# A change to a kernel

A Trainium2 kernel in raw Bass. Each change is traced through the code before it is run; then its result is given, and at the end why.

## The inputs

From the reference program:

~~~python
D_MODEL = 1024
BATCH = 1
SEQ = 512
DEPTH = 1
MEM_LEN = 256
FOX_HEADS = 8
FOX_HEAD_DIM = 64
DSA_HEADS = 8
DSA_HEAD_DIM = 64
IDX_HEADS = 8
IDX_DIM = 64
MEM_HEADS = 4
MEM_HEAD_DIM = 128
BRANCH_WIDTH = 512
N_BRANCHES = 3
D_FF = 2816
ROPE_THETA = 10000.0
Q_BLOCK = 128
TOPK_MAX = 256
EPS = 1e-6
SPLIT_SIZES = (
    BRANCH_WIDTH, BRANCH_WIDTH, BRANCH_WIDTH,
    FOX_HEADS,
    BRANCH_WIDTH, DSA_HEAD_DIM, DSA_HEAD_DIM,
    IDX_HEADS * IDX_DIM, IDX_DIM, IDX_HEADS,
    BRANCH_WIDTH,
    N_BRANCHES * D_MODEL,
)
SPLIT_POINTS = tuple(int(v) for v in np.cumsum(SPLIT_SIZES)[:-1])
D_IN = int(sum(SPLIT_SIZES))
D_MIX = D_MODEL
C_CONV = D_MIX // 2
C_POOL = D_MIX - C_CONV
CONV_HEADS = 8
CONV_WIDTH = 31
POOL_WINDOWS = (2, 4, 8, 16)
N_POOL_GROUPS = len(POOL_WINDOWS)
POOL_GROUP = C_POOL // N_POOL_GROUPS
D_IN_2 = 2 * C_CONV + C_POOL
D_FF_2 = ((8 * D_MODEL // 3 + 255) // 256) * 256
RMS_EPS = 1e-6
LN_EPS = 1e-5
_drawn_inputs = setup_inputs
def setup_inputs(seed=0):
    out = dict(first_inputs(seed))
    for name, value in second_inputs(seed + 1).items():
        if name != "x":
            out[name + "_2"] = value
    return out
def setup_inputs(seed=0):
    import zlib
    import numpy as np
    out = dict(_drawn_inputs(seed))
    spreads = {}
    factors = {'ffn1_norm': 4.72,
     'mix_norm': 4.511,
     'mem_norm': 8.0,
     'fox_q_norm': 8.0,
     'fox_k_norm': 8.0,
     'dsa_q_norm': 8.0,
     'dsa_k_norm': 8.0,
     'mem_q_norm': 8.0,
     'mem_k_norm': 8.0,
     'ffn2_norm': 6.614,
     'b_in_2': 38.186,
     'b_dw_2': 20.163,
     'ln_g_2': 84.683,
     'ln_b_2': 200.0,
     'g_mix_2': 8.0,
     's_pool_2': 8.0,
     'g_ffn_2': 8.0}
    for name, (base, spread) in spreads.items():
        noise = np.random.default_rng([zlib.crc32(name.encode()), seed]).standard_normal(out[name].shape)
        drawn = base * np.exp(spread * noise) if base else spread * noise
        out[name] = __import__('jax').numpy.asarray(drawn.astype(out[name].dtype))
    for name, factor in factors.items():
        out[name] = (out[name] * factor).astype(out[name].dtype)
    return out
~~~

## The kernel

This version passes the check below. Parts that the changes do not touch are left out, as marked.

~~~python
from contextlib import ExitStack
import numpy as np
import concourse.bass as bass
from concourse import mybir
ALU = mybir.AluOpType
ACT = mybir.ActivationFunctionType
F32 = mybir.dt.float32
F32R = mybir.dt.float32r
I32 = mybir.dt.int32
P = 128
D = 1024
S = 512
MEM = 256
DK = D // P
BW = 512
BK = BW // P
HEADS = 8
HD = 64
MHEADS = 4
FF = 2816
FC = FF // P
QB = S // P
TOPK = min(256, S // 4)
TAPS = 31
WINDOWS = (2, 4, 8, 16)
PADW = WINDOWS[-1]
EPS = 1e-6
LN_EPS = 1e-5
MASKED = -1.0e30
TAKEN = -3.0e38
TURN_RAD = float(2 * np.pi)
TURN_PARTS = (6.28125, 0.0019378662109375, -2.562999725341797e-06, 3.968374517882012e-09)
ROUNDER = 1.5 * 2.0 ** 23
PI_BELOW = 3.1415925
RING = 4
LEAD = 2
IN_STEPS = (["ik"] + ["fq"] * 4 + ["fk"] * 4 + ["iq", "mq", "iq", "dq"] + ["fv", "km", "vm", "dq"] * 3
            + ["fv", "km", "vm", "dk", "mq", "iq", "mq", "mq", "iq"])
GATES = 3 * DK
# ... lines 40 to 42 left out
U_IN = U_DN1 + N_DN
U_BR = U_IN + N_IN
U_WO = U_BR + N_BR
# ... lines 46 to 51 left out
UNITS = U_DN3 + N_DN
STACK = 4
BLOCK = P // STACK
STACKED = (1, 2, 3)
CONV_BLOCKS = len(STACKED) * STACK
TAP_GROUPS = (TAPS + STACK) // STACK
VEC_COLS = {}
# ... lines 59 to 64 left out
NV = sum(n for _, n in VEC_COLS.values())
IN2_STEPS = ["a", "s"] * 4 + ["p"] * 4
WINDOW_OF = (3, 2, 1, 0)
CONV_AFTER = {6: 1, 8: 2, 9: 3}
FIRST_GROUP = {1: 2, 2: 0, 3: 0}
DVE_TAPS = {0: TAPS, 1: STACK * FIRST_GROUP[1] - 1}
STEP_TAPS = {"a": 5, "s": 5, "p": 0}
ITEMS = ([("idx", h, q, (q + 1) * P) for q in range(1, QB) for h in range(HEADS)]
# ... lines 73 to 75 left out
N_IDX = sum(it[0] == "idx" for it in ITEMS)
PAIRS, IDX_PAIRS = len(ITEMS) // 2, N_IDX // 2
TURN_LAG, WEIGH_LAG = 1, 2
ROUNDS = TOPK // 8
FLUSH = 3
FILLS = ([14, 14, 20] + [{"idx": 12, "fox": 10, "dsa": 10, "mem": 8}[ITEMS[2 * p][0]] for p in range(PAIRS)]
         + [0] * WEIGH_LAG)
GATE_MM = 3 * DK
POOL_HALF = [(k, m) for ks, ms in (((7, 6), (2, 3, 6, 7)), ((5, 4), (2, 3, 6, 7)), ((7, 6, 5, 4), (4, 5)),
                                   ((7, 6, 5, 4), (0, 1))) for k in ks for m in ms]
def gate_steps():
    done, out = 0, []
    for n, k in enumerate(FILLS):
        done += k
        while len(out) < GATES and done >= GATE_MM * (len(out) + 1):
            out.append(n - FLUSH)
    return out + [PAIRS + WEIGH_LAG - 1] * (GATES - len(out))
GATE_STEP = gate_steps()
LAST_READ = [next(n for n in range(len(FILLS)) if sum(FILLS[:n + 1]) >= GATE_MM * (GATES - 1) + 3 * k + 3) - FLUSH
             for k in range(DK)]
def build(nc, T):
    ctx = ExitStack()
    with ctx:
        base = [16512]
        def at(name, shape, dt, offset=None):
            size = int(np.prod(shape[1:])) * 4
            if offset is None:
                offset = base[0]
                base[0] += size + (-size) % 32
            return nc.alloc_sbuf_tensor_at(name, shape, dt, offset=offset)
# ... lines 106 to 149 left out
        ident = at("identity", [P, P], F32)
        ones = at("ones", [P, P], F32)
        bd = at("ones_by_head", [P, P], F32)
        cmask = at("causal_mask", [P, S], F32)
        rstd = at("token_factor", [P, S], F32)
# ... lines 155 to 163 left out
        eps = at("epsilons", [P, 4], F32)
# ... lines 165 to 167 left out
        root = at("token_root", [P, 2, QB], F32)
        t_at = base[0]
        tiles = [at(f"tile{i}", [P, S], F32) for i in range(9)]
# ... lines 171 to 173 left out
        def v(name, c=0):
            o = VEC_COLS[name][0] + c
            return vec[:, o:o + 1]
        def gate_slot(g):
            if g < 15:
                return gates_own[:, g, :]
            if g < 19:
                return gates_late[:, g - 15, :]
            return gates_last[:, g - 19, :] if g < 23 else gates_end[:, 0, :]
# ... lines 183 to 192 left out
        out_t = at("out_t", [P, DK, S], F32, x_at)
        sel_at = [None, 0, 2 * P, 5 * P]
        bank = [ctx.enter_context(nc.psum_tensor(f"bank{i}", [P, S], F32)) for i in range(8)]
        sems = {}
        def sem(name):
            if name not in sems:
                sems[name] = ctx.enter_context(nc.semaphore(name))
            return sems[name]
        raw_loaded = [sem(f"raw_loaded{i}") for i in range(RING)]
        high_done, low_done, unit_done = sem("high_done"), sem("low_done"), sem("unit_done")
# ... lines 203 to 210 left out
        NORM = ("fq", "fk", "dk", "dq", "mq", "km")
        ROPE = ("iq", "ik", "dq", "dk")
        TURN = ("fv", "vm", "ik", "dk")
        INPUTS = ("ffn1", "mix", "ffn2", "mix2", "ffn3", "final")
        NORMS = ("ffn1", "mix", "mem", "ffn2", "mix2", "ln", "ffn3", "final")
        def fed(name, m):
            return INPUTS.index(name) * DK + m + 1
        def added(name, m):
            return fed(name, m) - DK
        def squares(name):
            return (INPUTS.index(name) + 1) * (POOL_SQUARES - 1) + (DK - 1) * (name not in ("ffn1", "mix"))
        def nth(name):
            return NORMS.index(name) + 1
        def upto_step(steps, kinds, j):
            return sum(k in kinds for k in steps[:j + 1])
        def chunk_of(steps, j):
            return steps[:j].count(steps[j])
        def tokens(kind):
            return MEM if kind in ("km", "vm") else S
        def heads(kind):
            return 1 if kind in ("mq", "km") else 2
        def chunk_id(n):
            kind, hd = ITEMS[n][:2]
            return {"fox": hd // 2, "dsa": 4 + hd // 2, "mem": 8 + hd}[kind]
        heads_bank = bank[7]
        norm_banks = bank[2:4]
        def ends_chunk(p):
            return IDX_PAIRS <= p < PAIRS and (p == PAIRS - 1 or chunk_id(2 * p) != chunk_id(2 * p + 2))
        def chunk_home(c):
            return (fq, dq, mq)[c // 4][:, c % 4, :]
        def chunk_parts(c):
            return (och[:, c - 8, :], ocl[:, c - 8, :]) if c >= 8 else (xh[:, c, :], xl[:, c, :])
        SPLITS = {}
        for c in range(8):
            SPLITS.setdefault(LAST_READ[c] + 1, []).append(c)
        for c in range(8, 12):
            end = max(p for p in range(IDX_PAIRS, PAIRS) if chunk_id(2 * p) == c) + WEIGH_LAG
            SPLITS.setdefault(max(end, LAST_READ[DK - 1] + 2), []).append(c)
        LAST = max(SPLITS) + 1
        POOL_SQUARES = 5
        MEM_STEP = 0
        SEARCH0 = HEADS // 2
        def gate_unit(g):
            return U_IN + len(IN_STEPS) + g
        def gates_at(n):
            return [g for g in range(GATES) if GATE_STEP[g] + 1 == n]
        def stacked_part(c, b, s):
            return stacked[s * BLOCK:(s + 1) * BLOCK, STACK * (c - 1) + b, TAPS - s:TAPS - s + S]
        def glu_part(c, b):
            return glu[b * BLOCK:(b + 1) * BLOCK, c, TAPS - 1:]
        block = ctx.enter_context(nc.Block())
        @block.sync
        def _(sp):
            sp.dma_start(raw[:, 0, :], T["weights"][0]).then_inc(raw_loaded[0], 16)
            sp.dma_start(vec[:, :], T["vectors"]).then_inc(sem("vectors_loaded"), 16)
            for c in range(4):
                sp.dma_start(h[:, 2 * c:2 * c + 2, :], T["x_t"][:, 2 * c:2 * c + 2, :]).then_inc(sem(f"x_loaded{c}"), 16)
                if c == 0:
                    sp.dma_start(raw[:, 1, :], T["weights"][1]).then_inc(raw_loaded[1], 16)
            for dst, src in ((ident, "identity"), (ones, "ones"), (bd, "ones_by_head"),
                             (cmask, "causal_mask")):
                sp.dma_start(dst[:, :], T[src]).then_inc(sem("constants_loaded"), 16)
            for u in range(2, RING):
                sp.dma_start(raw[:, u, :], T["weights"][u]).then_inc(raw_loaded[u], 16)
            sp.dma_start(pos[:, :], T["positions"]).then_inc(sem("positions_loaded"), 16)
            def weights(first, end):
                with sp.Fori(first, end) as i:
                    for s in range(RING):
                        sp.wait_ge(unit_done, i * RING + (s - RING + 1))
                        sp.dma_start(raw[:, s, :], T["weights"][bass.ds(i * RING + s, 1)].rearrange("a p n -> p (a n)")
                                     ).then_inc(raw_loaded[s], 16)
            weights(1, U_IN2 // RING)
            for u in range(U_IN2 // RING * RING, U_WO2 // RING * RING + 2 * RING):
                sp.wait_ge(unit_done, u - RING + 1)
                sp.dma_start(raw[:, u % RING, :], T["weights"][u]).then_inc(raw_loaded[u % RING], 16)
                for c in STACKED:
                    if u == U_IN2 + 2 * c + 6:
                        sp.wait_ge(sem("glu_done"), c + 1)
                        for b in range(STACK // 2):
                            for s in range(STACK):
                                sp.dma_start(stacked_part(c, b, s), glu_part(c, b)).then_inc(sem(f"stacked_low{c}"), 16)
            weights(U_WO2 // RING + 2, UNITS // RING)
            for m in range(DK):
                sp.wait_ge(sem("out_ready"), m + 1)
                sp.dma_start(T["out_t"][:, m, :], out_t[:, m, :]).then_inc(sem("out_stored"), 16)
            sp.wait_ge(sem("out_stored"), 16 * DK)
        @block.gpsimd
        def _(pool):
            def low_part(u, i=None):
                pool.wait_ge(high_done, u + 1 if i is None else i * RING + (u + 1))
                pool.tensor_tensor(wl[:, u % RING, :], raw[:, u % RING, :], wh[:, u % RING, :].bitcast(F32),
                                   ALU.subtract).then_inc(low_done, 1)
            def low_parts(first, end):
                start, stop = -(-first // RING), end // RING
                for u in range(first, start * RING):
                    low_part(u)
                with pool.Fori(start, stop) as i:
                    for s in range(RING):
                        low_part(s, i)
                for u in range(stop * RING, end):
                    low_part(u)
            added_up = [0]
            def add_square(total, square):
                pool.tensor_tensor(total, total, square, ALU.add).then_inc(sem("squares_added"), 1)
                added_up[0] += 1
                pool.wait_ge(sem("squares_added"), added_up[0])
            def add_squares(name):
                for m in range(1, POOL_SQUARES):
                    pool.wait_ge(sem("input_square"), fed(name, m))
                    add_square(tiles[0][:, :], tiles[m][:, :])
            low_part(0)
            low_part(1)
            add_squares("ffn1")
            low_parts(2, U_IN + 2)
            add_squares("mix")
            for j in range(2, len(IN_STEPS) + 2):
                low_part(U_IN + j)
                m = j - MEM_STEP - 4
                if 1 <= m < DK:
                    pool.wait_ge(sem("mem_square"), m + 1)
                    add_square(mem_in[:, 0, :], mem_in[:, m, :])
                i = j - 2
                if IN_STEPS[i] in NORM:
                    k, n = upto_step(IN_STEPS, NORM, i), tokens(IN_STEPS[i])
                    pool.wait_ge(sem("in_square_high"), k)
                    pool.tensor_tensor(sq_low[k % 2][:, 0:n], sq_in[k % 2][:, 0:n], sq_high[k % 2][:, 0:n].bitcast(F32),
                                       ALU.subtract).then_inc(sem("in_square_low"), 1)
            for g in range(GATES):
                low_part(gate_unit(g) + 2)
                pool.wait_ge(sem("gates_out"), g + 1)
                pool.tensor_tensor(gate_slot(g), gate_slot(g), rstd[:, :], ALU.mult).then_inc(sem("gates_scaled"), 1)
            low_parts(U_BR + 2, U_GU2 + 2)
            add_squares("ffn2")
            low_parts(U_GU2 + 2, U_IN2 + 2)
            add_squares("mix2")
            low_parts(U_IN2 + 2, U_GU3 + 2)
            add_squares("ffn3")
            low_parts(U_GU3 + 2, UNITS)
            add_squares("final")
        @block.tensor
        def _(pe):
            def products(out, u, k, rh, rl, start, stop):
                w = slice(k * P, (k + 1) * P)
                pe.matmul(out, wh[:, u % RING, w], rh, start=start, stop=False)
                pe.matmul(out, wl[:, u % RING, w], rh, start=False, stop=False)
                return pe.matmul(out, wh[:, u % RING, w], rl, start=False, stop=stop)
            def project(u, out, rh, rl, low_at, n=S):
                pe.wait_ge(low_done, low_at)
                for k in range(DK):
                    mm = products(out, u, k, rh[:, k, 0:n], rl[:, k, 0:n], k == 0, k == DK - 1)
                mm.then_inc(unit_done, 1)
            def spread_unit(u, rh, rl, low_at, first=(), held=(None,)):
                pe.wait_ge(low_done, low_at)
                for m in first or range(DK):
                    if first and m == held[0]:
                        pe.wait_ge(sem(held[1]), held[2])
                    mm = products(bank[m][:, :], u, m, rh, rl, bool(first), False)
                mm.then_inc(unit_done, 1)
            def spread_last(name, u, first, second):
                pe.wait_ge(low_done, u + 2)
                for m in range(DK):
                    mm = products(bank[m][:, :], u, m, *first, False, False)
                    if m == DK - 1:
                        mm.then_inc(unit_done, 1)
                    mm = products(bank[m][:, :], u + 1, m, *second, False, True)
                    mm.then_inc(sem(f"{name}_gathered") if m < DK - 1 else unit_done, 1)
            def pair_start(name, u0, out0, out1):
                for k in range(DK + 3):
                    for unit, out, c in ((u0, out0, k), (u0 + 1, out1, k - 3)):
# ... lines 380 to 383 left out
                        if unit == u0:
                            pe.wait_ge(sem("input_low"), fed(name, c))
                            if c == 0 and name != "ffn1":
                                pe.wait_ge(sem("residual_added"), added(name, 1))
                        mm = products(out, unit, c, xh[:, c, :], xl[:, c, :], c == 0, c == DK - 1)
                        if c == DK - 1:
                            mm.then_inc(unit_done, 1)
                sums(name)
            def sums(name):
                if name == "ffn1":
                    pe.wait_ge(sem("constants_loaded"), 16 * 4)
                pe.wait_ge(sem("squares_totalled"), (INPUTS.index(name) + 1) * (DK - POOL_SQUARES))
                for b in range(QB):
                    mm = pe.matmul(bank[4][:, b:b + 1], tiles[0][:, b * P:(b + 1) * P], ones[:, 0:1],
                                   start=True, stop=True)
                mm.then_inc(sem("norm_sum"), 1)
            def spread_factor(name):
                pe.wait_ge(sem("norm_inverse"), nth(name))
                for b in range(QB):
                    mm = pe.matmul(bank[5][:, b * P:(b + 1) * P], root[:, 1, b:b + 1].to_broadcast([P, P]),
                                   ident[:, :], start=True, stop=True)
                mm.then_inc(sem("norm_spread"), 1)
            def gate_up(name, feed, u0):
                pair_start(feed, u0, bank[0][:, :], bank[1][:, :])
                spread_factor(feed)
                project(u0 + 2, bank[2][:, :], xh, xl, u0 + 3)
                project(u0 + 3, bank[3][:, :], xh, xl, u0 + 4)
                with pe.Fori(1, FC // 2) as i:
                    for c in range(2):
                        pe.wait_ge(sem(f"{name}_banks"), i * 2 + (c - 1))
                        for g in range(2):
                            project(u0 + 2 * c + g, bank[2 * c + g][:, :], xh, xl, i * 4 + (u0 + 2 * c + g + 1))
            def down(name, feed, u0):
                pe.wait_ge(sem(f"{feed}_factor"), 1)
                pe.wait_ge(sem(f"{name}_split"), 3)
                for f in range(2):
                    spread_unit(u0 + f, hh[:, f, :], hl[:, f, :], u0 + f + 1, first=(4, 5, 6, 7, 0, 1, 2, 3) if f == 0 else (), held=(0, f"{name}_banks", FC))
                pe.wait_ge(sem(f"{name}_split"), FC)
                with pe.Fori(0, (FC - 6) // 4) as i:
                    for c in range(4):
                        f = bass.ds(i * 4 + (c + 2), 1)
                        spread_unit(u0 + 2 + c, hh[:, f, :].rearrange("p a n -> p (a n)"),
                                    hl[:, f, :].rearrange("p a n -> p (a n)"), i * 4 + (u0 + c + 3))
                pe.wait_ge(sem(f"{name}_split"), FC + 1)
                for f in range(FC - 4, FC - 2):
                    spread_unit(u0 + f, hh[:, f, :], hl[:, f, :], u0 + f + 1)
                spread_last(name, u0 + FC - 2, (hh[:, FC - 2, :], hl[:, FC - 2, :]), (hh[:, FC - 1, :], hl[:, FC - 1, :]))
# ... lines 431 to 482 left out
                        pe.wait_ge(sem("squares_added"), squares("mix") + DK - 1)
# ... lines 484 to 486 left out
                        mm.then_inc(sem("norm_sum"), 1)
# ... lines 488 to 492 left out
                        mm.then_inc(sem("norm_spread"), 1)
# ... lines 494 to 516 left out
            def fill(n):
                for _ in range(n):
                    next(filler, None)
            stepped(fill)
            def score_operands(n):
                kind, hd, q, ext = ITEMS[n]
                lo = HD * (hd % 2)
                if kind == "mem":
                    return mq[:, hd, q * P:(q + 1) * P], km[:, hd, 0:MEM]
                a = {"idx": iq, "fox": fq, "dsa": dq}[kind]
                left = a[lo:lo + HD, hd // 2, q * P:(q + 1) * P]
                right = (fk[lo:lo + HD, hd // 2, 0:ext] if kind == "fox"
                         else (ki if kind == "idx" else kd)[lo:lo + HD, 0:ext])
                return left, right
# ... lines 531 to 552 left out
            def turn(p):
                for n in (2 * p, 2 * p + 1):
                    s = n - N_IDX
                    pe.wait_ge(sem("probs"), s + 1)
                    if s >= 2:
                        pe.wait_ge(sem("turned_out"), s - 1)
                    for b in range(ITEMS[n][3] // P):
                        mm = pe.transpose(bank[5 + s % 2][:, b * P:(b + 1) * P], soft[n % 4][:, b * P:(b + 1) * P],
                                          ident[:, :])
                    mm.then_inc(sem("turned"), 1)
            def weigh_block(n, b):
                kind, hd, q, ext = ITEMS[n]
                lo, hi = (0, P) if kind == "mem" else (HD * (hd % 2), HD * (hd % 2) + HD)
                val = {"fox": lambda: fv[:, b, hd * HD:(hd + 1) * HD], "dsa": lambda: dv[:, b, :],
                       "mem": lambda: vm[:, b, hd * P:(hd + 1) * P]}[kind]()
                mm = pe.matmul(heads_bank[lo:hi, q * P:(q + 1) * P], val, probs_t[n % 2][:, b * P:(b + 1) * P],
                               start=(b == 0), stop=(b == ext // P - 1))
                if b == ext // P - 1:
                    mm.then_inc(sem("weighed"), 1)
# ... lines 572 to 648 left out
            def pool_map(i):
                if i == 0:
                    pe.wait_ge(sem("pool_weights_loaded"), 16)
                pe.wait_ge(sem("pooled"), i + 1)
                if i == 1:
                    pe.wait_ge(sem("taps_summed"), 2)
                if i >= 2:
                    pe.wait_ge(sem("pool_out"), i - 1)
                pe.matmul(maps[i % 2][:, :], wpool[:, WINDOW_OF[i], :], pooled[i][:, :], start=True, stop=True
                          ).then_inc(sem("pool_mapped"), 1)
            def ln_sums():
                pe.wait_ge(sem("taps_summed"), 2)
                pe.wait_ge(sem("taps_merged"), 1)
                pe.wait_ge(sem("conv_done"), 2)
                pe.wait_ge(sem("in2_taken"), len(IN2_STEPS) - 2)
                for c in range(4):
                    mm = pe.matmul(bank[0][:, :], ones[:, :], conv[:, c, :], start=(c == 0), stop=(c == 3))
                mm.then_inc(sem("ln_summed"), 1)
            def pool_half(first, end):
                for b in range(first, end):
# ... lines 669 to 678 left out
                    if b % DK == DK - 1:
                        mm.then_inc(unit_done, 1)
            pair_start("mix2", U_IN2, proj[0][:, :], proj[1][:, :])
            for j in range(2, len(IN2_STEPS)):
# ... lines 683 to 692 left out
            ln_sums()
            pe.wait_ge(sem("in2_taken"), len(IN2_STEPS))
            pool_half(0, 4)
            pool_map(2)
# ... lines 697 to 699 left out
            for b in range(QB):
                mm = pe.matmul(bank[1][:, b:b + 1], ln_sq[0][:, b * P:(b + 1) * P], ones[:, 0:1],
                               start=True, stop=True)
            mm.then_inc(sem("norm_sum"), 1)
            pool_half(DK, DK + 5)
            pe.wait_ge(sem("norm_inverse"), nth("ln"))
            for b in range(QB):
                mm = pe.matmul(bank[0][:, b * P:(b + 1) * P], root[:, 1, b:b + 1].to_broadcast([P, P]),
                               ident[:, :], start=True, stop=True)
            mm.then_inc(sem("norm_spread"), 1)
            pool_half(DK + 5, 4 * DK)
            for c in range(2):
                pe.wait_ge(sem("mixed_low"), 4 + c + 1)
                spread_unit(U_WO2 + 4 + c, wo2_high[:, c, :], wo2_low[:, c, :], U_WO2 + 4 + c + 1)
            pe.wait_ge(sem("mixed_low"), DK)
            spread_last("wo2", U_WO2 + 6, (wo2_high[:, 2, :], wo2_low[:, 2, :]), (wo2_high[:, 3, :], wo2_low[:, 3, :]))
            gate_up("g3", "ffn3", U_GU3)
            down("g3", "ffn3", U_DN3)
            pe.wait_ge(sem("residual_added"), added("final", 4))
            sums("final")
            pe.wait_ge(sem("residual_added"), added("final", 5))
            spread_factor("final")
        @block.scalar
        def _(act):
            def high(u, i=None):
                wait, trip = (lambda c: c) if i is None else (lambda c: i * 4 + c), u // RING + 1
                act.wait_ge(raw_loaded[u % RING], 16 * trip if i is None else i * 16 + 16 * trip)
                if u >= RING or i is not None:
                    act.wait_ge(unit_done, wait(u - RING + 1))
                act.copy(wh[:, u % RING, :], raw[:, u % RING, :]).then_inc(high_done, 1)
            def after(u, i=None):
                if u + LEAD < UNITS:
                    high(u + LEAD, i=i)
            def feed_chunk(name, gain, m):
                if gain:
                    act.activation(xh[:, m, :], h[:, m, :], ACT.Copy, scale=v(gain, m)).then_inc(sem("input_high"), 1)
                act.activation(tiles[m][:, :], h[:, m, :], ACT.Square).then_inc(sem("input_square"), 1)
            def feed_root(name, src, n=QB, count=D, bias=0):
                act.wait_ge(sem("norm_sum"), nth(name))
                act.activation(root[:, 0, 0:n], src[:, 0:n], ACT.Sqrt, bias=eps[:, bias:bias + 1], scale=1.0 / count
                               ).then_inc(sem("norm_root"), 1)
            def feed(name, gain, u_last):
                after(u_last)
                for m in range(DK):
                    act.wait_ge(sem("residual_added"), added(name, m))
                    feed_chunk(name, gain, m)
            def take_gates(n):
                for g in gates_at(n):
                    after(gate_unit(g))
                    act.wait_ge(unit_done, gate_unit(g) + 1)
                    act.copy(gate_slot(g), bank[g % 2][:, :]).then_inc(sem("gates_out"), 1)
            def stepped():
                n_steps = len(IN_STEPS)
                for j in range(n_steps + FLUSH):
# ... lines 754 to 768 left out
                    if 0 <= i < n_steps and IN_STEPS[i] in NORM:
# ... lines 770 to 772 left out
                        act.activation(norm_banks[k % 2][:, 0:n], norm_banks[k % 2][:, 0:n], ACT.Sqrt, bias=eps[:, 0:1],
                                       scale=float(heads(kind)) / P).then_inc(sem("in_rooted"), 1)
                    if j == 2:
                        act.wait_ge(sem("forget_in"), 1)
                        act.activation(forget[:, 1], forget[:, 0], ACT.Abs).then_inc(sem("act_own"), 1)
                        act.wait_ge(sem("act_own"), 2)
                        act.activation(forget[:, 1], forget[:, 1], ACT.Exp, scale=-1.0).then_inc(sem("act_own"), 1)
                        act.wait_ge(sem("act_own"), 3)
# ... lines 781 to 813 left out
            def gate_up(name, feed_name, u0):
                def pair(i):
                    for c in range(2):
                        after(u0 + 2 * c, i)
                        if c == 0 and i is None:
                            feed_root(feed_name, bank[4])
                            after(u0 + 1)
                        one = (0 if i is None else i * 2) + (c + 1)
                        act.wait_ge(sem(f"{name}_gate"), one)
                        act.activation(tiles[c][:, :], tiles[c][:, :], ACT.Silu).then_inc(sem(f"{name}_silu"), 1)
                        if c or i is not None:
                            after(u0 + 2 * c + 1, i)
                        act.wait_ge(sem(f"{name}_act"), one)
                        f = bass.ds(i * 2 + c, 1) if i is not None else slice(c, c + 1)
                        act.copy(hh[:, f, :].rearrange("p a n -> p (a n)"), tiles[2 + c][:, :]
                                 ).then_inc(sem(f"{name}_high"), 1)
                pair(None)
                with act.Fori(1, FC // 2) as i:
                    pair(i)
            def rotary_tables():
                act.wait_ge(sem("angles"), 1)
                act.activation(turns[:, :], ang[:, :], ACT.Abs).then_inc(sem("act_own"), 1)
                act.activation(sin[:, :], ang[:, :], ACT.Sin).then_inc(sem("sine"), 1)
                act.wait_ge(sem("act_own"), 1)
                act.activation(cos[:, :], turns[:, :], ACT.Sin, bias=eps[:, 2:3], scale=-1.0
                               ).then_inc(sem("sine"), 1)
            def down(u0, loads=(), between=None):
                for f in range(2):
                    after(u0 + f)
                if between:
                    between()
                with act.Fori(0, (FC - 6) // 4) as i:
                    for c in range(4):
                        after(u0 + 2 + c, i)
                for f in range(FC - 4, FC - 2):
                    after(u0 + f)
                for dst, src, name in loads:
                    act.dma_start(dst, T[src]).then_inc(sem(name), 16)
                after(u0 + FC - 2)
# ... lines 853 to 866 left out
            def bias(hd):
                act.dma_start(fbias[hd % 4][:, :], T["forget_sums"][hd, :].partition_broadcast(P)
                              ).then_inc(sem(f"bias_loaded{hd % 4}"), 16)
# ... lines 870 to 920 left out
            def sigmoids(m):
                for n in range(3):
                    g = gate_slot(n * DK + m)
                    act.activation(g, g, ACT.Sigmoid).then_inc(sem("gate_ready"), 1)
# ... lines 925 to 941 left out
            def stack(c):
                act.wait_ge(sem("glu_done"), c + 1)
                for b in range(STACK // 2, STACK):
                    for s in range(STACK):
                        act.dma_start(stacked_part(c, b, s), glu_part(c, b)).then_inc(sem(f"stacked_high{c}"), 16)
            def take_conv(c):
                act.wait_ge(sem("taps_gathered"), c)
                act.activation(conv[:, c, :], conv_bank[:, :], ACT.Identity, bias=v("b_dw_2", c)
                               ).then_inc(sem("conv_done"), 1)
            def map_out(i):
                g = WINDOW_OF[i]
                act.wait_ge(sem("pool_mapped"), i + 1)
                act.activation(ymix_pool[:, g, :], maps[i % 2][:, :], ACT.Copy, scale=v("s_pool_2", g)
                               ).then_inc(sem("pool_out"), 1)
            def map_high(i):
                g = WINDOW_OF[i]
                act.wait_ge(sem("pool_out"), i + 1)
                act.copy(wo2_high[:, 4 + g, :], ymix_pool[:, g, :]).then_inc(sem("mixed_high"), 1)
            def take_map(i):
                map_out(i)
                map_high(i)
# ... lines 963 to 988 left out
            after(U_WO2)
            feed_root("ln", bank[1], count=4 * P, bias=1)
            after(U_WO2 + 1)
            for c in range(4):
                act.wait_ge(sem("ln_scaled"), c + 1)
                act.activation(ymix[:, c, :], ymix[:, c, :], ACT.Silu, bias=v("ln_b_2", c)).then_inc(sem("ln_out"), 1)
                act.wait_ge(sem("ln_out"), c + 1)
                act.copy(wo2_high[:, c, :], ymix[:, c, :]).then_inc(sem("mixed_high"), 1)
                if c in (0, 2):
                    after(U_WO2 + 2 + c // 2)
            for u in range(U_WO2 + 4, U_GU3 - 1):
                after(u)
            feed("ffn3", "g_ffn_2", U_GU3 - 1)
            gate_up("g3", "ffn3", U_GU3)
            down(U_DN3)
            feed("final", None, UNITS - 1)
            feed_root("final", bank[4])
        @block.vector
        def _(dve):
            owned = [0]
            def own(ins):
                owned[0] += 1
                ins.then_inc(sem("dve_own"), 1)
                dve.wait_ge(sem("dve_own"), owned[0])
            def low(name, gain, m):
                dve.wait_ge(sem("input_high"), fed(name, m))
                dve.scalar_tensor_tensor(out=xl[:, m, :], in0=h[:, m, :], scalar=v(gain, m),
                                         in1=xh[:, m, :].bitcast(F32), op0=ALU.mult, op1=ALU.subtract
                                         ).then_inc(sem("input_low"), 1)
            def inverse(name, n=QB):
                dve.wait_ge(sem("norm_root"), nth(name))
                dve.reciprocal(root[:, 1, 0:n], root[:, 0, 0:n]).then_inc(sem("norm_inverse"), 1)
            def total_squares(name):
                for i, m in enumerate((*range(POOL_SQUARES + 1, DK), 0)):
                    if m:
                        dve.wait_ge(sem("input_square"), fed(name, m))
                    else:
                        dve.wait_ge(sem("squares_added"), squares(name))
                    total = tiles[POOL_SQUARES] if m else tiles[0]
                    dve.tensor_tensor(total[:, :], tiles[POOL_SQUARES][:, :], tiles[m][:, :], ALU.add
                                      ).then_inc(sem("squares_totalled"), 1)
                    dve.wait_ge(sem("squares_totalled"), INPUTS.index(name) * (DK - POOL_SQUARES) + i + 1)
            def factor(name):
                total_squares(name)
                inverse(name)
                dve.wait_ge(sem("norm_spread"), nth(name))
                dve.tensor_copy(rstd[:, :], bank[5][:, :]).then_inc(sem(f"{name}_factor"), 1)
                dve.wait_ge(sem(f"{name}_factor"), 1)
            def feed(name, gain, gathered, u_last, share, parts=True):
                for m in range(DK):
                    if m < DK - 1:
                        dve.wait_ge(sem(f"{gathered}_gathered"), m + 1)
                    else:
                        dve.wait_ge(unit_done, u_last + 1)
                    dve.scalar_tensor_tensor(out=h[:, m, :], in0=bank[m][:, :], scalar=share,
                                             in1=h[:, m, :], op0=ALU.mult, op1=ALU.add
                                             ).then_inc(sem("residual_added"), 1)
                    if parts and m:
                        low(name, gain, m - 1)
                if parts:
                    low(name, gain, DK - 1)
            def gate_up(name, u0):
                dve.sem_inc(sem(f"{name}_split"), 1)
                with dve.Fori(0, FC // 2) as i:
                    for c in range(2):
                        one = i * 2 + (c + 1)
                        dve.wait_ge(unit_done, i * 4 + (u0 + 2 * c + 1))
                        dve.tensor_tensor(tiles[c][:, :], bank[2 * c][:, :], rstd[:, :], ALU.mult
                                          ).then_inc(sem(f"{name}_gate"), 1)
                        dve.wait_ge(unit_done, i * 4 + (u0 + 2 * c + 2))
                        dve.wait_ge(sem(f"{name}_split"), one)
                        dve.tensor_tensor(tiles[2 + c][:, :], bank[2 * c + 1][:, :], rstd[:, :], ALU.mult
                                          ).then_inc(sem(f"{name}_banks"), 1)
                        dve.wait_ge(sem(f"{name}_silu"), one)
                        dve.wait_ge(sem(f"{name}_banks"), one)
                        dve.tensor_tensor(tiles[2 + c][:, :], tiles[2 + c][:, :], tiles[c][:, :], ALU.mult
                                          ).then_inc(sem(f"{name}_act"), 1)
                        dve.wait_ge(sem(f"{name}_high"), one)
                        f = bass.ds(i * 2 + c, 1)
                        dve.tensor_tensor(hl[:, f, :].rearrange("p a n -> p (a n)"), tiles[2 + c][:, :],
                                          hh[:, f, :].rearrange("p a n -> p (a n)").bitcast(F32), ALU.subtract
                                          ).then_inc(sem(f"{name}_split"), 1)
            def stepped():
                n_steps = len(IN_STEPS)
                for j in range(n_steps + FLUSH):
                    if j - MEM_STEP == 12:
                        inverse("mem", MEM // P)
                    if j < n_steps:
                        n = tokens(IN_STEPS[j])
                        i = j - 4
                        if i >= 0:
                            for kinds, name in ((TURN, "turned"), (NORM, "normed"), (ROPE, "roped")):
                                if IN_STEPS[i] in kinds:
                                    dve.wait_ge(sem(f"in_{name}"), upto_step(IN_STEPS, kinds, i))
                        dve.wait_ge(unit_done, U_IN + j + 1)
                        dve.tensor_tensor(t_in[j % 4][:, 0:n], proj[j % 3][:, 0:n],
                                          (mem_rstd if n == MEM else rstd)[:, 0:n], ALU.mult
# ... lines 1086 to 1151 left out
                        dve.wait_ge(sem("norm_spread"), nth("mem"))
# ... lines 1153 to 1185 left out
            def kept(q):
                return sel[:, sel_at[q]:sel_at[q] + (q + 1) * P]
            def search(r):
                q, r = 1 + r // ROUNDS, r % ROUNDS
                own(dve.max(mx8[:, :], kept(q)))
                own(dve.match_replace(kept(q), mx8[:, :], kept(q), TAKEN))
                if r == ROUNDS - 1:
                    own(dve.tensor_scalar(kept(q), kept(q), TAKEN / 2, MASKED, ALU.is_gt, ALU.mult))
# ... lines 1194 to 1208 left out
            def normalise(n):
                ext, s, c = ITEMS[n][3], n - N_IDX, n % 4
                dve.wait_ge(sem("exped"), s + 1)
                if s >= 4:
                    dve.wait_ge(sem("probs"), s - 3)
                dve.reciprocal(stat[:, 2, c:c + 1], stat[:, 1, c:c + 1]).then_inc(sem("sum_inverse"), 1)
# ... lines 1215 to 1242 left out
            def merge_low(m):
                dve.wait_ge(sem("merged_high"), m + 1)
                dve.tensor_tensor(mgl[:, m, :], tiles[3 + m % 2][:, :], mgh[:, m, :].bitcast(F32), ALU.subtract
                                  ).then_inc(sem("merged_low"), 1)
# ... lines 1247 to 1316 left out
            def merge():
                dve.wait_ge(sem("taps_summed"), 2)
                dve.wait_ge(sem("taps_gathered"), 1)
                dve.tensor_tensor(conv[:, 1, :], conv[:, 1, :], conv_bank[:, :], ALU.add).then_inc(sem("taps_merged"), 1)
            def pool_low(i):
                g = WINDOW_OF[i]
                dve.wait_ge(sem("mixed_high"), i + 1)
                dve.tensor_tensor(wo2_low_pool[:, g, :], ymix_pool[:, g, :], wo2_high[:, 4 + g, :].bitcast(F32), ALU.subtract
                                  ).then_inc(sem("mixed_low"), 1)
            conv_taps, done = taps(), 0
            for j, kind in enumerate(IN2_STEPS):
                c = chunk_of(IN2_STEPS, j)
                out = {"a": tiles[c % 2][:, :], "s": sig[:, c % 2, :], "p": pool_in[:, c, PADW:]}[kind]
                dve.wait_ge(unit_done, U_IN2 + j + 1)
                dve.tensor_tensor(out, proj[j % 3][:, :], rstd[:, :], ALU.mult).then_inc(sem("in2_taken"), 1)
                if kind == "s":
                    if c:
# ... lines 1334 to 1337 left out
                    dve.scalar_tensor_tensor(out=glu[:, c, TAPS - 1:], in0=tiles[c % 2][:, :],
                                             scalar=v("b_in_2", c), in1=sig[:, c % 2, :],
                                             op0=ALU.add, op1=ALU.mult).then_inc(sem("glu_done"), 1)
                    dve.wait_ge(sem("glu_done"), c + 1)
                if kind == "p":
# ... lines 1343 to 1354 left out
            def add_ln_square(c):
                dve.wait_ge(sem("ln_square"), c + 1)
                dve.tensor_tensor(ln_sq[0], ln_sq[0], ln_sq[c], ALU.add).then_inc(sem("ln_squares_added"), 1)
                dve.wait_ge(sem("ln_squares_added"), c)
            dve.wait_ge(sem("ln_summed"), 1)
# ... lines 1360 to 1366 left out
                add_ln_square(c)
            inverse("ln")
            dve.wait_ge(sem("norm_spread"), nth("ln"))
            for c in range(4):
                dve.wait_ge(sem("centred"), c + 1)
                dve.scalar_tensor_tensor(out=ymix[:, c, :], in0=conv[:, c, :], scalar=v("ln_g_2", c),
                                         in1=bank[0][:, :], op0=ALU.mult, op1=ALU.mult
                                         ).then_inc(sem("ln_scaled"), 1)
            for c in range(4):
                dve.wait_ge(sem("mixed_high"), 4 + c + 1)
                dve.tensor_tensor(wo2_low[:, c, :], ymix[:, c, :], wo2_high[:, c, :].bitcast(F32), ALU.subtract
                                  ).then_inc(sem("mixed_low"), 1)
            feed("ffn3", "g_ffn_2", "wo2", U_GU3 - 1, 1.0)
            factor("ffn3")
            gate_up("g3", U_GU3)
            feed("final", None, "g3", UNITS - 1, 1.0, parts=False)
            total_squares("final")
            inverse("final")
            dve.wait_ge(sem("norm_spread"), nth("final"))
            for m in range(DK):
                dve.scalar_tensor_tensor(out=out_t[:, m, :], in0=h[:, m, :], scalar=v("g_final_2", m),
                                         in1=bank[5][:, :], op0=ALU.mult, op1=ALU.mult
                                         ).then_inc(sem("out_ready"), 1)
def column_units(w):
    n = w.shape[1] // P
    return w.reshape(DK, P, n, P).transpose(2, 1, 0, 3).reshape(n, P, DK * P)
def row_units(w):
    return w.reshape(-1, P, D)
def gate_up_units(gate, up):
    g, u = column_units(gate), column_units(up)
    return np.stack([g, u], axis=1).reshape(-1, P, DK * P)
def mixed_units(w):
    b = w.reshape(DK, P, DK, P).transpose(0, 2, 1, 3)
    pools = np.stack([b[k, m] for k, m in POOL_HALF]).reshape(4, DK, P, P).transpose(0, 2, 1, 3)
    return np.concatenate([pools.reshape(4, P, DK * P), row_units(w[:BW])])
def in_units(w, w_mem):
    sizes = (BW, BW, BW, HEADS, BW, HD, HD, BW, HD, HEADS, BW, 3 * D)
    fq, fk, fv, ff, dq, dk, dv, iq, ik, iw, mq, g = np.split(w, np.cumsum(sizes)[:-1], axis=1)
    pad = np.zeros((D, P - HD - 2 * HEADS), w.dtype)
    cols = {"ik": np.concatenate([ik, ff, iw, pad], axis=1), "dk": np.concatenate([dk, dv], axis=1),
            "iq": iq, "fq": fq, "fk": fk, "fv": fv, "dq": dq, "mq": mq, "km": w_mem[:, :BW], "vm": w_mem[:, BW:]}
    units = {k: column_units(x) for k, x in cols.items()}
    steps = [units[k][IN_STEPS[:j].count(k)] for j, k in enumerate(IN_STEPS)]
    return np.concatenate([np.stack(steps), column_units(g)])
def branch_units(w):
    b = w.reshape(3, BK, P, DK, P).transpose(3, 0, 1, 2, 4).reshape(-1, P, P)
    return b.reshape(N_BR, DK, P, P).transpose(0, 2, 1, 3).reshape(N_BR, P, DK * P)
def pair_units(w):
    u = column_units(w)
    order = [x for c in range(4) for x in (c, 4 + c)] + [8 + g for g in WINDOW_OF]
    return u[order]
def by_chunk(x):
    return np.ascontiguousarray(x.T.reshape(DK, P, -1).transpose(1, 0, 2))
def vectors(a):
    out = np.zeros((P, NV), np.float32)
    def put(name, cols):
        o, n = VEC_COLS[name]
        out[:, o:o + n] = cols
# ... lines 1425 to 1427 left out
    for name in ("fox_q_norm", "fox_k_norm", "dsa_q_norm", "dsa_k_norm"):
        put(name, np.tile(a[name][0], 2)[:, None])
# ... lines 1430 to 1438 left out
    put("inv_freq", np.tile(inverse_frequencies(), 4)[:, None])
# ... lines 1440 to 1442 left out
def inverse_frequencies():
    return np.float32(10000.0) ** (-np.arange(0, HD, 2, dtype=np.float32) / np.float32(HD))
def constants():
    i = np.arange(P)
    ident = np.eye(P, dtype=np.float32)
    by_head = (i[:, None] // HD == i[None, :] // HD).astype(np.float32)
    mask = np.zeros((P, S), np.float32)
    mask[:, S - P:] = np.where(i[None, :] <= i[:, None], 0.0, MASKED)
    tri = np.ones((P, S), np.float32)
    tri[:, :P] = i[:, None] <= i[None, :]
    return {"identity": ident, "ones": np.ones((P, P), np.float32), "ones_by_head": by_head,
            "causal_mask": mask, "triangle": tri}
def kernel(**inputs):
# ... lines 1456 to 1475 left out
    T = {n: nc.dram_tensor(n, x.shape, mybir.dt.from_np(x.dtype), kind="ExternalInput").ap()
         for n, x in arrays.items()}
    T["out_t"] = nc.dram_tensor("out_t", (P, DK, S), F32, kind="ExternalOutput").ap()
    T["forget_sums"] = nc.dram_tensor("forget_sums", (HEADS, S), F32, kind="Internal").ap()
# ... lines 1480 to 1484 left out
~~~

## The check

Each version is built for the chip and then run in the instruction-level simulator with its race detector on. The run must end, and the outputs must be finite and agree with the reference within bounds. A version can fail by a data race, a semaphore race, a deadlock, NaN or inf, wrong values, a read of memory that it has not written, or a refusal by the build. The simulator fills memory that was never written with NaN and refuses most reads of bytes that still belong to an earlier tile.

## Change 1, to the kernel above

~~~diff
--- before.py
+++ after.py
@@ -248,6 +248,8 @@
             SPLITS.setdefault(max(end, LAST_READ[DK - 1] + 2), []).append(c)
         LAST = max(SPLITS) + 1
         POOL_SQUARES = 5
+        POOL_OUT = 2
+        FINAL_ADDS = 2
         MEM_STEP = 0
         SEARCH0 = HEADS // 2
         def gate_unit(g):
@@ -290,8 +292,8 @@
                             for s in range(STACK):
                                 sp.dma_start(stacked_part(c, b, s), glu_part(c, b)).then_inc(sem(f"stacked_low{c}"), 16)
             weights(U_WO2 // RING + 2, UNITS // RING)
-            for m in range(DK):
-                sp.wait_ge(sem("out_ready"), m + 1)
+            for i, m in enumerate(range(POOL_OUT, DK)):
+                sp.wait_ge(sem("out_ready"), i + 1)
                 sp.dma_start(T["out_t"][:, m, :], out_t[:, m, :]).then_inc(sem("out_stored"), 16)
             sp.wait_ge(sem("out_stored"), 16 * DK)
         @block.gpsimd
@@ -347,6 +349,10 @@
             add_squares("ffn3")
             low_parts(U_GU3 + 2, UNITS)
             add_squares("final")
+            pool.wait_ge(sem("out_factor"), 1)
+            for m in range(POOL_OUT):
+                pool.wait_ge(sem("out_gained"), m + 1)
+                pool.tensor_tensor(out_t[:, m, :], out_t[:, m, :], rstd[:, :], ALU.mult).then_inc(sem("pool_out_ready"), 1)
         @block.tensor
         def _(pe):
             def products(out, u, k, rh, rl, start, stop):
@@ -716,9 +722,21 @@
             gate_up("g3", "ffn3", U_GU3)
             down("g3", "ffn3", U_DN3)
             pe.wait_ge(sem("residual_added"), added("final", 4))
-            sums("final")
-            pe.wait_ge(sem("residual_added"), added("final", 5))
+            pe.wait_ge(sem("squares_totalled"), (len(INPUTS) - 1) * (DK - POOL_SQUARES) + FINAL_ADDS)
+            for b in range(QB):
+                pe.matmul(bank[4][:, b:b + 1], tiles[0][:, b * P:(b + 1) * P], ones[:, 0:1],
+                          start=(b == 0), stop=False, skip_group_check=True)
+            pe.wait_ge(sem("input_square"), fed("final", DK - 1))
+            for b in range(QB):
+                mm = pe.matmul(bank[4][:, b:b + 1], tiles[DK - 1][:, b * P:(b + 1) * P], ones[:, 0:1],
+                               start=False, stop=(b == QB - 1), skip_group_check=True)
+            mm.then_inc(sem("norm_sum"), 1)
+            pe.wait_ge(sem("residual_added"), added("final", 6))
             spread_factor("final")
+            for b in range(QB):
+                mm = pe.matmul(bank[6][:, b * P:(b + 1) * P], root[:, 1, b:b + 1].to_broadcast([P, P]),
+                               ident[:, :], start=True, stop=True)
+            mm.then_inc(sem("spread_again"), 1)
         @block.scalar
         def _(act):
             def high(u, i=None):
@@ -1001,8 +1019,20 @@
             feed("ffn3", "g_ffn_2", U_GU3 - 1)
             gate_up("g3", "ffn3", U_GU3)
             down(U_DN3)
-            feed("final", None, UNITS - 1)
+            act.activation(root[:, 0, 0:1], eps[:, 0:1], ACT.Sqrt).then_inc(sem("act_own"), 1)
+            act.wait_ge(sem("act_own"), 4)
+            for m in range(DK):
+                act.wait_ge(sem("residual_added"), added("final", m))
+                feed_chunk("final", None, m)
+                if m < POOL_OUT:
+                    act.activation(out_t[:, m, :], h[:, m, :], ACT.Copy, scale=v("g_final_2", m)
+                                   ).then_inc(sem("out_gained"), 1)
             feed_root("final", bank[4])
+            act.wait_ge(sem("spread_again"), 1)
+            act.copy(rstd[:, :], bank[6][:, :]).then_inc(sem("out_factor"), 1)
+            for m in range(POOL_OUT):
+                act.wait_ge(sem("pool_out_ready"), m + 1)
+                act.dma_start(T["out_t"][:, m, :], out_t[:, m, :]).then_inc(sem("out_stored"), 16)
         @block.vector
         def _(dve):
             owned = [0]
@@ -1034,8 +1064,8 @@
                 dve.wait_ge(sem("norm_spread"), nth(name))
                 dve.tensor_copy(rstd[:, :], bank[5][:, :]).then_inc(sem(f"{name}_factor"), 1)
                 dve.wait_ge(sem(f"{name}_factor"), 1)
-            def feed(name, gain, gathered, u_last, share, parts=True):
-                for m in range(DK):
+            def feed(name, gain, gathered, u_last, share, parts=True, count=DK):
+                for m in range(count):
                     if m < DK - 1:
                         dve.wait_ge(sem(f"{gathered}_gathered"), m + 1)
                     else:
@@ -1379,11 +1409,24 @@
             feed("ffn3", "g_ffn_2", "wo2", U_GU3 - 1, 1.0)
             factor("ffn3")
             gate_up("g3", U_GU3)
-            feed("final", None, "g3", UNITS - 1, 1.0, parts=False)
-            total_squares("final")
+            def last_residual():
+                dve.wait_ge(unit_done, UNITS)
+                dve.scalar_tensor_tensor(out=h[:, DK - 1, :], in0=bank[DK - 1][:, :], scalar=1.0,
+                                         in1=h[:, DK - 1, :], op0=ALU.mult, op1=ALU.add
+                                         ).then_inc(sem("residual_added"), 1)
+            feed("final", None, "g3", UNITS - 1, 1.0, parts=False, count=DK - 1)
+            done = (len(INPUTS) - 1) * (DK - POOL_SQUARES)
+            dve.wait_ge(sem("input_square"), fed("final", POOL_SQUARES + 1))
+            dve.tensor_tensor(tiles[POOL_SQUARES][:, :], tiles[POOL_SQUARES][:, :], tiles[POOL_SQUARES + 1][:, :], ALU.add
+                              ).then_inc(sem("squares_totalled"), 1)
+            dve.wait_ge(sem("squares_totalled"), done + 1)
+            dve.wait_ge(sem("squares_added"), squares("final"))
+            dve.tensor_tensor(tiles[0][:, :], tiles[0][:, :], tiles[POOL_SQUARES][:, :], ALU.add
+                              ).then_inc(sem("squares_totalled"), 1)
+            last_residual()
             inverse("final")
             dve.wait_ge(sem("norm_spread"), nth("final"))
-            for m in range(DK):
+            for m in range(POOL_OUT, DK):
                 dve.scalar_tensor_tensor(out=out_t[:, m, :], in0=h[:, m, :], scalar=v("g_final_2", m),
                                          in1=bank[5][:, :], op0=ALU.mult, op1=ALU.mult
                                          ).then_inc(sem("out_ready"), 1)
~~~

### Trace

1. Hunks in order.
 - Constants `POOL_OUT = 2` and `FINAL_ADDS = 2`.
 - SP stores only chunks 2 to 7, and still waits for `out_stored` at 128.
 - GpSimd multiplies `out_t` chunks 0 and 1 by `rstd`, using `out_factor`, `out_gained` and `pool_out_ready`.
 - TensorE replaces `sums("final")` with two groups of four matmuls into `bank[4]` columns 0 to 3. It waits for residual 6 instead of 5, and adds a second spread into `bank[6]` with `spread_again`.
 - ScalarE unrolls the last feed and adds a Sqrt into `root[:, 0, 0:1]`, two gained copies into `out_t`, a copy `bank[6]` to `rstd`, and two DMAs.
 - VectorE `feed` gains `count`. The tail adds tiles 6 and 5, then tile 0, does residual 7 late, and writes only chunks 2 to 7.

2. Output counts. SP trips are i=0, m=2, wait 1; i=3, m=5, wait 4; i=5, m=7, wait 6. VectorE increments `out_ready` once per m in 2..7, in that order, so wait i+1 covers chunk i+2. Six SP DMAs give 96 and two ScalarE DMAs give 32, together 128 = `16 * DK`. Could different increments meet the wait? The semaphore is shared by two queues, but the one printed wait asks for the total of all eight DMAs, so no subset reaches it. Since the Trainium skill says a DMA has landed only at its full 16, the total proves all eight landed. The wait closes the count.

3. Residual numbers. `INPUTS.index("final")` is 5, so `fed("final", m)` = 41+m and `added` = 33+m. VectorE `feed(..., count=DK - 1)` does m=0..6, values 33..39; `last_residual` gives 40. With `count` 7, m never reaches DK-1, so every trip waits for `g3_gathered` m+1, at most 7. `spread_last` increments that seven times. `last_residual` waits for `unit_done` at UNITS, the wait the old m=7 trip used.

4. Total of squares. Five earlier norms gave 3 each, so `done` = 15. The first add waits for `input_square` 47, meaning tiles 5 and 6 are written, and increments to 16; VectorE waits for 16. Then `squares("final")` = 6*4+7 = 31: the printed Pool additions are six times four, plus seven for `mem_in`. The second add forms tile 0 from tiles 0 to 4 plus 5 and 6, count 17. TensorE waits for `(6-1)*3 + 2` = 17. Tile 7 is not in this sum; it enters by the second matmul group, after `input_square` 48. All eight squares enter once.

5. Accumulation in `bank[4]`. b=0 has start=True: the bits of the whole bank over all four quadrants clear, and column 0 is written. b=1..3 have start=False and find clear bits, so they overwrite. Then tile 7 adds to columns 0..3, whose bits are set. Would the one start destroy a sibling column? It comes first, before any sibling is written, and no later start touches the bank. The Trainium skill's PSUM page gives exactly this form: `first_mm` only on the first matmul issued there, with groups on disjoint columns. Stops on columns 0 to 2 are never set; the same page says `last_mm` has no observable effect, and the calls carry `skip_group_check=True`.

6. Is `bank[4]` free? TensorE waits for 37, the residual read of m=4. Is `bank[5]` free at `spread_factor`? The wait is for 39, which covers m=5 at 38. `bank[6]` is read at 39, covered by the same wait. `bank[7]` may still be read by `last_residual`, but no new matmul targets it. VectorE reads `bank[5]` after `norm_spread`, while TensorE writes `bank[6]` and ScalarE later reads `bank[6]`: different banks. ScalarE reads `bank[4]` only after `norm_sum` reaches 8, attached to the last matmul.

7. Is there a cycle? VectorE reaches count 17 without needing the new matmuls. It then does residual 40, since the last unit was issued before the matmuls. ScalarE squares tile 7 and gives 48, TensorE finishes the sum, ScalarE takes the root, VectorE inverts, TensorE spreads twice, ScalarE copies `rstd`, GpSimd multiplies, ScalarE stores. GpSimd's `out_gained` 1 and 2 were given before `feed_root`. Each wait looks backward in this chain.

8. ScalarE prefetch. The removed `feed` began with `after(UNITS - 1)`, which tests `u + LEAD < UNITS` and does nothing. `feed_chunk("final", None, m)` writes only the square. Nothing is lost with it.

9. The new Sqrt writes `root[:, 0, 0:1]`. Its last reader was the ffn3 reciprocal. That fed `norm_inverse`, the spread, the ffn3 `rstd`, and then `g3_gate`, for which ScalarE waited. The write is ordered. `act.wait_ge(sem("act_own"), 4)`: printed increments are one in `rotary_tables` and two in the forget steps, so this one is the fourth. Lines 781 to 813 are left out and may hold others; the wait cannot be fully counted. If fewer than the printed three existed it would hang, but the existing waits for 2 and 3 agree with three. Even an early pass leaves `feed_root` behind a chain through `norm_sum`: TensorE needs ScalarE's `input_square` increments, made on an in-order queue after this Sqrt. The result of the Sqrt itself is unused.

10. `rstd` is overwritten by ScalarE. The last readers are VectorE's g3 multiplications, whose results feed `down`, whose gathers precede the residuals that ScalarE awaited. No printed VectorE instruction reads `rstd` afterwards; the final outputs use `bank[5]`. GpSimd reads it after `out_factor`. All operands of the GpSimd multiplication are SBUF, so the PSUM prohibition does not apply; the `bank[6]` read is ScalarE's, which may read PSUM.

11. Early write to `out_t`. ScalarE now writes chunks 0 and 1 after residuals 33 and 34, while `down` is still reading `hh`, `hl`, `wh` and `wl`. `out_t` lies at `x_at`, with 16 KiB per partition. The layout lines are left out, so which buffer owns those bytes is not printed. If it is the xh/xl area, its last TensorE readers are the g3 gate and up projections, whose `unit_done` precedes the products feeding `down`. VectorE's `low` reads of `xh` precede those through `input_low`. That area is live together with `hh` during `gate_up`, so it cannot share bytes with `hh`. No printed line opens a conflict.

12. Same-engine read after write. VectorE reads h chunk 7 in the last loop after `last_residual` wrote it. The chain is 40, ScalarE square 48, TensorE sum, `norm_root` 8, then `inverse`, so it is complete. On chunks 0 and 1, ScalarE reads h after its wait; GpSimd reads and writes `out_t` in place after `out_gained` m+1, and the DMA waits for `pool_out_ready` m+1.

13. Values. Chunks 0 and 1 become (h × gain) × factor; the others are (h × gain) × the same factor. `bank[6]` is built from the same `root[:, 1]` as `bank[5]`. The difference is rounding.

14. Weighing. No certain fault appears. The residual doubts are the unprinted address of `out_t` and the unprinted uses of `act_own`. The riskiest new access is the early ScalarE write into `out_t`, closed for the feed area by `act.wait_ge(sem("residual_added"), added("final", m))`. The forecast is that the version passes.

Verdict before the run: it passes the check (chance of passing: 83 in 100).

### Result

The version passed the check. It also gave the right result on a Trainium2 chip.

## Why change 1 passed

A near version failed with a data race:

~~~text
PsumBankConflict: PSUM bank conflict (core 0): Activation READ(bank5) and the earlier DVE READ(bank5) both use PSUM bank 5, partitions 0-31, and nothing orders them: the earlier instruction is DVE instruction #1077 and engine Activation is only synchronized with DVE instructions through #1072.
[cut]
~~~

From that version to this one:

~~~diff
--- before.py
+++ after.py
@@ -249,5 +249,5 @@
         LAST = max(SPLITS) + 1
         POOL_SQUARES = 5
-        POOL_OUT = 3
+        POOL_OUT = 2
         FINAL_ADDS = 2
         MEM_STEP = 0
@@ -732,6 +732,10 @@
                                start=False, stop=(b == QB - 1), skip_group_check=True)
             mm.then_inc(sem("norm_sum"), 1)
-            pe.wait_ge(sem("residual_added"), added("final", 5))
+            pe.wait_ge(sem("residual_added"), added("final", 6))
             spread_factor("final")
+            for b in range(QB):
+                mm = pe.matmul(bank[6][:, b * P:(b + 1) * P], root[:, 1, b:b + 1].to_broadcast([P, P]),
+                               ident[:, :], start=True, stop=True)
+            mm.then_inc(sem("spread_again"), 1)
         @block.scalar
         def _(act):
@@ -1025,6 +1029,6 @@
                                    ).then_inc(sem("out_gained"), 1)
             feed_root("final", bank[4])
-            act.wait_ge(sem("norm_spread"), nth("final"))
-            act.copy(rstd[:, :], bank[5][:, :]).then_inc(sem("out_factor"), 1)
+            act.wait_ge(sem("spread_again"), 1)
+            act.copy(rstd[:, :], bank[6][:, :]).then_inc(sem("out_factor"), 1)
             for m in range(POOL_OUT):
                 act.wait_ge(sem("pool_out_ready"), m + 1)
~~~

The weak place is the end. VectorE reads the factor as `in1=bank[5][:, :]` for its output chunks, while ScalarE must copy the same factor to `rstd` for GpSimd, which cannot read PSUM. In the near version both engines waited only for `norm_spread` and then read `bank[5]`. The message reports exactly two unordered reads, by Activation and DVE, on bank 5, partitions 0-31. DVE instruction #1077 is likely one of the output multiplications, which follow the last point ScalarE had synchronized with.

The rule comes from the message and the Trainium skill's PSUM page: two engines on one bank and quadrant collide, read against read included.

Here TensorE writes a second spread to another bank, and ScalarE does `act.copy(rstd[:, :], bank[6][:, :])` after `spread_again`. VectorE keeps bank 5. The last VectorE read of bank 6 is residual m=6, at count 39, and `pe.wait_ge(sem("residual_added"), added("final", 6))` waits for 5*8+7-8 = 39 before the spreads. The original kernel had VectorE alone reading the final factor. `POOL_OUT` going from 3 to 2 only moves one chunk between engines and separates no reads.

The trace in hindsight. Step 6 decided it: different banks for the two readers, and the wait for 39 before bank 6 is reused. Step 10 repeats that ScalarE is the engine reading `bank[6]`. Step 9 left the full count of `act_own` open because lines are left out, and step 11 rested on the unprinted address `x_at`. The pass shows that the wait for 4 ends and that the early writes to `out_t` raised no error in the simulator, and the chip run gave the right result. Step 14 ranked the `out_t` write as the riskiest access, whereas the near version's run shows the bank shared by ScalarE and VectorE reads to be the place that broke.

To carry over. When a change gives a second engine a read of a PSUM result that another engine already reads, check whether the two reads are ordered or lie in different banks, since two reads of one bank and quadrant also collide. If a new bank is used, check that the writer waits for that bank's previous reader.
